# A change to a kernel

A Trainium2 kernel in Tile for eight cores. Each change is traced through the code before it is run; then its result is given, and at the end why.

## The inputs

From the reference program:

~~~python
D_MODEL = 1024
BATCH = 1
SEQ = 1024
DEPTH = 1
DEC_BATCH = 1
DEC_SEQ = 1024
PAST_LEN = 128
N_META = 16
GRID_W = 64
HEAD_DIM = 64
N_Q_HEADS = 8
N_KV_HEADS = 2
ATTN_WIDTH = N_Q_HEADS * HEAD_DIM
KV_WIDTH = N_KV_HEADS * HEAD_DIM
LRU_WIDTH = D_MODEL - ATTN_WIDTH
LRU_BLOCKS = 8
LRU_BLOCK_W = LRU_WIDTH // LRU_BLOCKS
IN_WIDTH = ATTN_WIDTH + 2 * KV_WIDTH + 2 * LRU_WIDTH
CONV_W = 4
CONV_LEFT = 2
LRU_C = 8.0
ROPE_AXIS_DIM = HEAD_DIM // 2
ROPE_THETA = 10000.0
Q_BLOCK = 128
FFN_HIDDEN = -(-8 * D_MODEL // (3 * 256)) * 256
EPS = 1e-6
kernel_name = "hymba_griffin_axial_gqa_encoder"
_drawn_inputs = setup_float32
def setup_float32(seed: int = 0) -> dict:
    key = jax.random.key(0)
    ks = jax.random.split(key, 24)
    f32 = jnp.float32
    nrm = lambda k, shape, scale: scale * jax.random.normal(k, shape, f32)
    gain = lambda k, shape: 1.0 + 0.02 * jax.random.normal(k, shape, f32)
    u = jax.random.uniform(ks[14], (DEPTH, 2, LRU_WIDTH), f32, minval=0.9, maxval=0.999)
    s = u ** (1.0 / LRU_C)
    lru_lam = jnp.log(s) - jnp.log1p(-s)
    return {
        "x_prompt": jax.random.normal(ks[0], (BATCH, SEQ, D_MODEL), f32),
        "x_sample": jax.random.normal(ks[1], (DEC_BATCH, DEC_SEQ, D_MODEL), f32),
        "meta_tokens": nrm(ks[2], (N_META, D_MODEL), 1.0),
        "norm_mix_g": gain(ks[3], (DEPTH, D_MODEL)),
        "w_in": nrm(ks[4], (DEPTH, D_MODEL, IN_WIDTH), D_MODEL ** -0.5),
        "q_norm_g": gain(ks[5], (DEPTH, HEAD_DIM)),
        "k_norm_g": gain(ks[6], (DEPTH, HEAD_DIM)),
        "conv_w": nrm(ks[7], (DEPTH, CONV_W, LRU_WIDTH), CONV_W ** -0.5),
        "conv_b": nrm(ks[8], (DEPTH, LRU_WIDTH), 0.01),
        "lru_w_a": nrm(ks[9], (DEPTH, 2, LRU_BLOCKS, LRU_BLOCK_W, LRU_BLOCK_W), LRU_BLOCK_W ** -0.5),
        "lru_b_a": nrm(ks[10], (DEPTH, 2, LRU_WIDTH), 0.01),
        "lru_w_x": nrm(ks[11], (DEPTH, 2, LRU_BLOCKS, LRU_BLOCK_W, LRU_BLOCK_W), LRU_BLOCK_W ** -0.5),
        "lru_b_x": nrm(ks[12], (DEPTH, 2, LRU_WIDTH), 0.01),
        "lru_lam": lru_lam,
        "attn_out_g": gain(ks[15], (DEPTH, ATTN_WIDTH)),
        "lru_out_g": gain(ks[16], (DEPTH, LRU_WIDTH)),
        "w_out": nrm(ks[17], (DEPTH, D_MODEL, D_MODEL), D_MODEL ** -0.5),
        "norm_ffn_g": gain(ks[18], (DEPTH, D_MODEL)),
        "w_gate_up": nrm(ks[19], (DEPTH, D_MODEL, 2 * FFN_HIDDEN), D_MODEL ** -0.5),
        "w_down": nrm(ks[20], (DEPTH, FFN_HIDDEN, D_MODEL), FFN_HIDDEN ** -0.5),
        "final_norm_g": gain(ks[21], (D_MODEL,)),
    }
def setup_float32(seed=0):
    import zlib
    import numpy as np
    out = dict(_drawn_inputs(seed))
    spreads = {}
    factors = {'q_norm_g': 4.66,
     'k_norm_g': 4.675,
     'lru_b_a': 21.95,
     'lru_b_x': 8.0,
     'attn_out_g': 14.993,
     'lru_out_g': 15.025,
     'norm_ffn_g': 5.18,
     'final_norm_g': 7.489}
    for name, (base, spread) in spreads.items():
        noise = np.random.default_rng([zlib.crc32(name.encode()), seed]).standard_normal(out[name].shape)
        drawn = base * np.exp(spread * noise) if base else spread * noise
        out[name] = __import__('jax').numpy.asarray(drawn.astype(out[name].dtype))
    for name, factor in factors.items():
        out[name] = (out[name] * factor).astype(out[name].dtype)
    return out
def setup_inputs():
    return {k: jnp.asarray(v).astype(jnp.bfloat16) for k, v in setup_float32(0).items()}
~~~

## The kernel

This version passes the check below. Parts that the changes do not touch are left out, as marked.

~~~python
import numpy as np
import concourse.bass as bass
from concourse import mybir
from concourse.libnrt import ArmIdentity
from concourse.replica_groups import get_dma_mask_from_physical
F32 = mybir.dt.float32
BF = mybir.dt.bfloat16
ACT = mybir.ActivationFunctionType
ALU = mybir.AluOpType
AX = mybir.AxisListType
EPS = 1e-6
D = 1024
# ... lines 13 to 17 left out
DEPTH = 3
# ... lines 19 to 21 left out
def _core_table():
# ... lines 23 to 26 left out
    ra = row[:, None] * freqs
# ... lines 28 to 37 left out
def kernel(tc, ins, outs):
    nc = tc.nc
    V, S, G, T, SY = nc.vector, nc.scalar, nc.gpsimd, nc.tensor, nc.sync
# ... lines 41 to 51 left out
    with es:
        cst = es.enter_context(tc.sbuf_pool(name="cst", bufs=1))
        wp = es.enter_context(tc.sbuf_pool(name="wp", bufs=1))
        keep = es.enter_context(tc.sbuf_pool(name="keep", bufs=1))
        pp = es.enter_context(tc.psum_pool(name="pp", bufs=1))
        def ps(tag, shape, dt=F32, name="ps"):
            return pp.tile(shape, dt, name=name, tag=tag, bufs={"A": 2, "B": 2, "M": 1, "O": 1, "F": 2}[tag])
        x_sb = keep.tile([128, 3, D], BF, name="x_sb")
        tab = cst.tile([128, TW], F32, name="tab")
        idf = cst.tile([128, 128], F32, name="idf")
        idb = cst.tile([128, 128], BF, name="idb")
# ... lines 63 to 67 left out
        S.dma_start(out=idf[:], in_=ident_d[:, :])
        S.dma_start(out=prow0[:], in_=ins["norm_mix_g"][0, :].rearrange("(k p) -> k p", p=128))
# ... lines 70 to 80 left out
        wring = []
        def dep(i, j):
            tc.add_manual_dep(i.ins, j.ins.name, mybir.DependencyInfo(mybir.DependencyClass.Sync, mybir.DependencyReason.DATA), reason="order")
        def wload(name, src, pool=None):
            t = wp.tile([128, 8, 256], BF, name=name, tag="w", bufs=NW) if pool is None else pool.tile([128, 8, 256], BF, name=name, tag="w2", bufs=NW2)
            i = SY.dma_start(out=t[:] if src.shape[1] == 8 else t[:].rearrange("p (k h) n -> p k (h n)", k=2), in_=src)
            wring.append(i)
            if len(wring) > DEPTH:
                dep(i, wring[-1 - DEPTH])
            return t
# ... lines 91 to 94 left out
        SY.dma_start(out=x_sb[0:16, 2, :], in_=ins["meta_tokens"][:, :])
        SY.dma_start(out=x_sb[16:17, 2, :], in_=xs[0][0, 0:1, :])
        SY.dma_start(out=x_sb[17:18, 2, :], in_=xs[1][0, 0:1, :])
        SY.dma_start(out=tab[:], in_=table[bass.ds(base, 128), :])
        SY.dma_start(out=gk[:], in_=ins["k_norm_g"][0, :].partition_broadcast(128))
        load_win(3)
        load_win(4)
        SY.dma_start(out=gq[:], in_=ins["q_norm_g"][0, :].partition_broadcast(128))
# ... lines 103 to 118 left out
        gusrc = ins["w_gate_up"][0].rearrange("(k p) (two n) -> p k two n", p=128, two=2)
# ... lines 120 to 123 left out
        wk = es.enter_context(tc.sbuf_pool(name="wk", bufs=1))
        was = contextlib.ExitStack()
        wa = was.enter_context(tc.sbuf_pool(name="wa", bufs=1))
        onesf = cst.tile([128, 128], F32, name="onesf")
# ... lines 128 to 131 left out
        warm = cst.tile([128, 1], F32, name="warm")
# ... lines 133 to 135 left out
        gffn, gao, glo = prm2[:, 0:8], prm2[:, 8:12], prm2[:, 12:16]
# ... lines 137 to 149 left out
        qT = [keep.tile([128, 8, 128], BF, name="qT%d" % s) for s in range(2)]
# ... lines 151 to 157 left out
        gl = wk.tile([128, 4, 256], BF, name="gl")
        glg = wk.tile([128, 4, 256], BF, name="glg")
# ... lines 160 to 163 left out
        ra = cst.tile([128, 2], F32, name="ra")
        rl = cst.tile([128, 2], F32, name="rl")
# ... lines 166 to 186 left out
        S.activation(out=warm[:], in_=onesf[:, 0:1], func=ACT.Exp)
        def pe_warm(n, tag="O", src=None):
            pw = ps(tag, [128, 512], name="pw")
            for _ in range(n):
                r = glg[:, 0:2, :] if src is None else src
                T.matmul(pw[:], lhsT=r.rearrange("p a b -> p (a b)")[:, 0:128] if src is None else idb[:], rhs=r, start=True, stop=True, skip_group_check=True)
        pe_warm(5)
        V.tensor_copy(out=idb[:], in_=idf[:])
        def xtr(s):
            n = 128 if s < 2 else NE
            pt = ps("A", [128, 8, 128], BF, name="xtp")
# ... lines 198 to 207 left out
        p0 = ps("M", [128, 8], BF, name="p0")
        T.transpose(p0[:, 0:8], prow0[:], idb[0:8, 0:8])
        V.tensor_copy(out=gmix[:], in_=p0[:, 0:8])
        def pkm(s):
            n = 128 if s < 2 else NE
            pk = ps("B" if s < 2 else "F", [128, 256], name="pk")
# ... lines 214 to 227 left out
        p1 = ps("M", [128, 44], BF, name="p1")
        T.transpose(p1[:], prow1[:], idb[0:44, 0:44])
# ... lines 230 to 233 left out
        V.tensor_copy(out=prm[:], in_=p1[:])
        V.scalar_tensor_tensor(out=e1[:], in0=lam, scalar=-1.0, in1=lam, op0=ALU.mult, op1=ALU.max)
        S.activation(out=e1[:], in_=e1[:], func=ACT.Exp, scale=-1.0)
        S.activation(out=e1[:], in_=e1[:], func=ACT.Ln, bias=onesf[:, 0:1])
        pe_warm(3)
# ... lines 239 to 250 left out
        for a in range(8):
            S.activation(out=dcv[:, a, :], in_=idb[:], func=ACT.Copy, scale=prm[:, a:a + 1])
        kev(0, pk0)
        kev(1, pk1)
        def plm(c):
            pl = ps("A", [128, TT], name="pl")
            for k in range(8):
                T.matmul(pl[:], lhsT=win[3 + c // 2][:, k, (c % 2) * 128:(c % 2) * 128 + 128], rhs=xT[:, k, :], start=(k == 0), stop=(k == 7))
# ... lines 259 to 271 left out
        def kchain(lo, hi):
            c0, c1, g = lo * 64, hi * 64, hi - lo
            V.tensor_tensor(out=ksq[:, c0:c1], in0=kf[:, c0:c1], in1=kf[:, c0:c1], op=ALU.mult)
            V.tensor_reduce(out=kss[:, lo:hi], in_=ksq[:, c0:c1].rearrange("p (a d) -> p a d", d=64), axis=AX.X, op=ALU.add)
# ... lines 276 to 278 left out
            if lo == 0:
# ... lines 280 to 282 left out
                V.tensor_tensor(out=kt1[:, c0:c1], in0=kt1[:, c0:c1], in1=kt2[:, c0:c1], op=ALU.add)
# ... lines 284 to 286 left out
            yield
# ... lines 288 to 292 left out
        pkt = ps("O", [128, 4, 128], BF, name="pkt")
        for a in range(4):
            T.transpose(pkt[:, a, :], krot[:, a, :], idb[:])
        kdone = V.tensor_copy(out=kv_mine[:, 0:512], in_=pkt[:].rearrange("p a t -> p (a t)"))
        dep(wring[-2], kdone)
        with tc.collective(replica_groups=GROUPS, shared_outs=[kv_all[:]], sems=1) as cc:
            i0 = cc.remote_dma_broadcast_einops(kv_all[:], kv_mine[:], remote_sem=cc.sems[0], repeat="R p f -> S p R f")
            cc.wait_inc(cc.sems[0], i0, acquire=[kv_all[:]])
        rtab(gq, CQ[:], SQ[:])
        prb = ps("M", [128, TT], name="prb")
        T.matmul(prb[:], lhsT=onesf[:], rhs=diag[:], start=True, stop=True)
        S.copy(out=Rb[:], in_=prb[:])
        for a in range(8, 16):
            S.activation(out=dcv[:, a, :], in_=idb[:], func=ACT.Copy, scale=prm[:, a:a + 1])
        S.activation(out=warm[:], in_=onesf[:, 0:1], func=ACT.Exp)
# ... lines 308 to 316 left out
        V.tensor_scalar(out=emt[:], in0=ext[:, :, 14:16], scalar1=is0, scalar2=None, op0=ALU.mult)
        V.tensor_scalar(out=epv[:, :, 0:4], in0=ext[:, :, 18:22], scalar1=not0, scalar2=None, op0=ALU.mult)
        def slab_rest(s, E):
            E.tensor_copy(out=slab[s][:, :, 2:18], in_=ext[:, :, 0:16])
            E.tensor_copy(out=slab[s][:, :, 18:19], in_=ext[:, :, 16 + s:17 + s])
            E.tensor_tensor(out=slab[s][:, :, 19:21], in0=epv[:, :, 2 * s:2 * s + 2], in1=emt[:], op=ALU.add)
            E.tensor_scalar(out=slab[s][:, :, 149:150], in0=ext[:, :, 22 + s:23 + s], scalar1=not7, scalar2=None, op0=ALU.mult)
        slab_rest(0, V)
        slab_rest(1, G)
        kmc = kchain(4, 6)
        next(kmc)
        wo = [load_k2("wo%d" % c, ins["w_out"][0, c * 256:(c + 1) * 256, :]) for c in range(4)]
        gu = [load_gu(j) for j in range(6)]
        def kmeta():
            pkm2 = ps("M", [128, 2, 16], BF, name="pkm")
            for a in range(2):
                T.transpose(pkm2[:, a, :], krot[0:16, 4 + a, :], idb[0:16, 0:16])
            V.tensor_copy(out=kT_m[:], in_=pkm2[:])
        QS = [{}, {}]
        def q_proj(s):
            pq = ps("O" if s == 0 else "F", [128, 512], name="pq")
            for k in range(8):
                for c in range(2):
                    T.matmul(pq[:, c * 256:(c + 1) * 256], lhsT=xT[:, k, s * 128:(s + 1) * 128], rhs=win[c][:, k, :], start=(k == 0 and c == 0), stop=(k == 7), skip_group_check=True)
            t1 = wa.tile([128, 8, 64], F32, name="qt1_%d" % s, tag="qs", bufs=4)
            t2 = wa.tile([128, 8, 64], F32, name="qt2_%d" % s, tag="qs", bufs=4)
            qn = wa.tile([128, 8, 64], F32, name="qn%d" % s, tag="qs", bufs=4)
            qrot = wa.tile([128, 8, 128], BF, name="qrot%d" % s, tag="qrot")
            qss = wa.tile([128, 8], F32, name="qss%d" % s)
            G.memset(qrot[:, :, 64:65], 0.0)
            p8 = pq[:].rearrange("p (h d) -> p h d", h=8)
            S.activation(out=t1[:], in_=p8, func=ACT.Square, scale=rx[:, s:s + 1])
            QS[s] = (t1, t2, qn, qrot, qss, p8)
        def q_stat(s):
            t1, t2, qn, qrot, qss, p8 = QS[s]
            V.tensor_reduce(out=qss[:], in_=t1[:], axis=AX.X, op=ALU.add)
            rsqrt(qss[:], qss[:], 1.0 / 64, 8)
            G.tensor_scalar(out=qss[:], in0=qss[:], scalar1=rx[:, s:s + 1], scalar2=None, op0=ALU.mult)
        def q_norm(s):
            t1, t2, qn, qrot, qss, p8 = QS[s]
            V.tensor_tensor(out=qn[:], in0=p8, in1=qss[:].unsqueeze(2).to_broadcast([128, 8, 64]), op=ALU.mult)
        def q_rope(s, E, E2):
            t1, t2, qn, qrot, qss, p8 = QS[s]
            q4 = qn[:].rearrange("p h (a e i) -> p h a e i", a=2, e=2)
            t4 = t2[:].rearrange("p h (a e i) -> p h a e i", a=2, e=2)
            s4 = SQ[:].rearrange("p (a e i) -> p a e i", a=2, e=2)
            E2.tensor_tensor(out=t1[:], in0=qn[:], in1=CQ[:].unsqueeze(1).to_broadcast([128, 8, 64]), op=ALU.mult)
            for hh in range(2):
                E.tensor_tensor(out=t4[:, :, :, hh, :], in0=q4[:, :, :, 1 - hh, :], in1=s4[:, :, hh, :].unsqueeze(1).to_broadcast([128, 8, 2, 16]), op=ALU.mult)
            E.tensor_tensor(out=t1[:], in0=t1[:], in1=t2[:], op=ALU.add)
            E.tensor_copy(out=qrot[:, :, 0:64], in_=t1[:])
            E2.tensor_tensor(out=qrot[:, :, 65:128], in0=t1[:, :, 0:63], in1=qrot[:, :, 0:63], op=ALU.subtract)
        def q_tr(s, tag="M"):
            qrot = QS[s][3]
            pqt = ps(tag, [128, 8, 128], BF, name="pqt")
            for hd in range(8):
                T.transpose(pqt[:, hd, :], qrot[:, hd, :], idb[:])
            if s:
                return lambda: V.tensor_copy(out=qT[s][:], in_=pqt[:])
            V.tensor_copy(out=qT[s][:], in_=pqt[:])
# ... lines 377 to 379 left out
        def lru_alloc(s):
            w = wa if s == 0 else wk
            L[s].update(
                cc=w.tile([128, 4, 147], BF, name="cc%d" % s),
                tr=(wk.tile([128, 4, 147], F32, name="tr_f", tag="hf", bufs=2), wk.tile([128, 4, 128], F32, name="tr_b", tag="hb", bufs=2)),
# ... lines 385 to 390 left out
                recv=keep.tile([128, 8, 16], F32, name="recv%d" % s))
            G.memset(L[s]["ta"][:], 0.0)
            G.memset(L[s]["tu"][:], 0.0)
        def conv(s, cp):
            pc = ps("F", [128, 2, 147], name="pc")
            for ci in range(2):
                c = cp * 2 + ci
                for j in range(4):
                    T.matmul(pc[:, ci, :], lhsT=dcv[:, j * 4 + c, :], rhs=slab[s][:, c, j:j + 147], start=(j == 0), stop=(j == 3), skip_group_check=True)
            for ci in range(2):
                c = cp * 2 + ci
                if s:
                    S.activation(out=L[s]["cc"][:, c, :], in_=pc[:, ci, :], func=ACT.Identity, bias=prm[:, 16 + c:17 + c])
                    continue
                V.tensor_scalar(out=L[s]["cc"][:, c, :], in0=pc[:, ci, :], scalar1=prm[:, 16 + c:17 + c], scalar2=None, op0=ALU.add)
        def gates(s, c, d, tag="F"):
            X = L[s]
            n, o = ((147, 0), (128, 19))[d]
            pgt = ps(tag, [128, 2, 147], name="pgt")
            for gi in range(2):
                T.matmul(pgt[:, gi, 0:n], lhsT=wbd[:, gi, d * 4 + c, :], rhs=X["cc"][:, c, o:147], start=True, stop=True, skip_group_check=True)
            for gi in range(2):
                bias = hba[:, gi * 8 + d * 4 + c:gi * 8 + d * 4 + c + 1]
                dst = (X["tr"], X["ti"])[gi][d][:, c, :]
                kw = dict(accum_out=X["sumt"][:, 4 * d + c:4 * d + c + 1]) if gi == 0 else {}
                S.activation(out=dst, in_=pgt[:, gi, 0:n], func=ACT.Tanh, bias=bias, scale=0.5, **kw)
        def lru_a(s, d):
            X = L[s]
            n = (147, 128)[d]
            for c in range(4):
                S.activation(out=X["a"][d][:, c, 0:n], in_=X["tr"][d][:, c, :], func=ACT.Exp, bias=sh[:, 4 * d + c:4 * d + c + 1], scale=sh[:, 4 * d + c:4 * d + c + 1])
        def lru_ac(s, d, c):
            X = L[s]
            n = (147, 128)[d]
            S.activation(out=X["a"][d][:, c, 0:n], in_=X["tr"][d][:, c, :], func=ACT.Exp, bias=sh[:, 4 * d + c:4 * d + c + 1], scale=sh[:, 4 * d + c:4 * d + c + 1])
        def lru_sum(s):
            X = L[s]
            V.tensor_reduce(out=X["msum"][:], in_=X["tr"][0][:, :, 0:19], axis=AX.X, op=ALU.add)
            V.tensor_tensor(out=X["sumt"][:, 0:4], in0=X["sumt"][:, 0:4], in1=X["msum"][:], op=ALU.subtract)
            V.tensor_tensor(out=X["sumt"][:], in0=X["sumt"][:], in1=sh[:], op=ALU.mult)
            V.tensor_tensor(out=X["sumt"][:], in0=X["sumt"][:], in1=s64[:], op=ALU.add)
            S.activation(out=X["pay"][:, 0:8], in_=X["sumt"][:], func=ACT.Exp)
        def lru_ti(s, d):
            X = L[s]
            n = (147, 128)[d]
            V.tensor_scalar(out=X["ti"][d][:], in0=X["ti"][d][:], scalar1=1.0, scalar2=None, op0=ALU.add)
            V.tensor_tensor(out=X["ti"][d][:], in0=X["ti"][d][:], in1=X["cc"][:, :, 147 - n:147], op=ALU.mult)
        def lru_om_a(s, d):
            X = L[s]
            n = (147, 128)[d]
            a = X["a"][d]
            om = wk.tile([128, 4, 147], F32, name="om", tag="om", bufs=2)
            V.scalar_tensor_tensor(out=om[:, :, 0:n], in0=a[:, :, 0:n], scalar=-1.0, in1=a[:, :, 0:n], op0=ALU.mult, op1=ALU.mult)
            V.tensor_scalar(out=om[:, :, 0:n], in0=om[:, :, 0:n], scalar1=1.0, scalar2=0.0, op0=ALU.add, op1=ALU.max)
            return om
        def lru_om_b(s, d, om):
            n = (147, 128)[d]
            mu = wk.tile([128, 4, 147], BF, name="mu", tag="mu", bufs=2)
            S.activation(out=mu[:, :, 0:n], in_=om[:, :, 0:n], func=ACT.Sqrt)
            L[s]["mu%d" % d] = mu
        def lru_scan(s, d):
            X = L[s]
            n = (147, 128)[d]
            a, u = X["a"][d], X["u"][d]
            if d == 0:
                G.memset(a[:, :, 0:1], 0.0)
                G.memset(a[:, :, 18:19], 0.0)
            else:
                G.memset(a[:, :, 128:129], 0.0)
            V.tensor_tensor(out=u[:, :, 0:n], in0=X["mu%d" % d][:, :, 0:n], in1=X["ti"][d][:], op=ALU.mult)
            if d == 0:
                V.memset(u[:, :, 18:19], 0.0)
                h_f = wk.tile([128, 4, 147], F32, name="h_f", tag="hf", bufs=2)
                V.tensor_tensor_scan(flat(h_f), flat(a), flat(u), 0.0, ALU.mult, ALU.add)
                V.tensor_copy(out=X["pay"][:, 8:12], in_=h_f[:, :, 146])
                V.tensor_copy(out=X["tu"][:, 0, :, 0], in_=h_f[:, :, 15])
            else:
                G.memset(u[:, :, 128:129], 0.0)
                h_b = wk.tile([128, 4, 129], F32, name="h_b", tag="hb", bufs=2)
                V.tensor_tensor_scan(flat(h_b)[:, ::-1], flat(a)[:, ::-1], flat(u)[:, ::-1], 0.0, ALU.mult, ALU.add)
                V.tensor_copy(out=X["pay"][:, 12:16], in_=h_b[:, :, 0])
        def lru_send(s):
            X = L[s]
            with tc.collective(replica_groups=GROUPS, shared_outs=[X["recv"][:]], sems=1) as cc:
                i0 = cc.remote_dma_broadcast_einops(X["recv"][:], X["pay"][:], remote_sem=cc.sems[0], repeat="R p f -> S p R f")
                cc.wait_inc(cc.sems[0], i0, acquire=[X["recv"][:]])
        def lru_fold(s):
            X = L[s]
            ta, tu = X["ta"], X["tu"]
            tf = wk.tile([128, 2, 4, 9], F32, name="tf%d" % s)
            rv = X["recv"][:].rearrange("p r (w d c) -> p r w d c", w=2, d=2)
            for d in range(2):
                for w, dst in ((0, ta), (1, tu)):
                    src = rv[:, :, w, d, :] if d == 0 else rv[:, ::-1, w, d, :]
                    V.tensor_copy(out=dst[:, d, :, 1:9], in_=src.rearrange("p r c -> p c r"))
            V.tensor_tensor_scan(tf[:].rearrange("p d c j -> p (d c j)"), ta[:].rearrange("p d c j -> p (d c j)"), tu[:].rearrange("p d c j -> p (d c j)"), 0.0, ALU.mult, ALU.add)
            sel = wk.tile([128, 2, 4, 8], F32, name="sel%d" % s)
            V.tensor_tensor(out=sel[:], in0=tf[:, :, :, 0:8], in1=tab[:, 132:148].rearrange("p (d j) -> p d j", d=2).unsqueeze(2).to_broadcast([128, 2, 4, 8]), op=ALU.mult)
            cy = wk.tile([128, 2, 4], F32, name="cy%d" % s)
            V.tensor_reduce(out=cy[:], in_=sel[:], axis=AX.X, op=ALU.add)
            V.tensor_copy(out=X["u"][0][:, :, 18], in_=cy[:, 0, :])
            V.tensor_copy(out=X["u"][1][:, :, 128], in_=cy[:, 1, :])
        def lru_scan2(s, d):
            X = L[s]
            a, u = X["a"][d], X["u"][d]
            g = wk.tile([128, 4, (147, 129)[d]], BF, name="g_%d%d" % (d, s), tag="g_%d" % d)
            sl = slice(None) if d == 0 else slice(None, None, -1)
            V.tensor_tensor_scan(flat(g)[:, sl], flat(a)[:, sl], flat(u)[:, sl], 0.0, ALU.mult, ALU.add)
            X["g%d" % d] = g
        def lru_y(s):
            X = L[s]
            g_f, g_b = X["g0"], X["g1"]
            y = wk.tile([128, 4, 128], BF, name="y%d" % s, tag="y")
            ts = slice(s * 128, s * 128 + 128)
            V.tensor_tensor(out=g_b[:, :, 0:128], in0=g_f[:, :, 19:147], in1=g_b[:, :, 0:128], op=ALU.add)
            V.tensor_tensor(out=y[:], in0=g_b[:, :, 0:128], in1=gl[:, :, ts], op=ALU.mult)
            V.tensor_tensor(out=yg[:, s], in0=g_b[:, :, 0:128], in1=glg[:, :, ts], op=ALU.mult)
            V.tensor_tensor(out=y[:], in0=y[:], in1=y[:], op=ALU.mult)
            X["y"] = y
        def lru_rl(s):
            pss = ps("M", [128, 1], name="pss")
            for c in range(4):
                T.matmul(pss[:], lhsT=L[s]["y"][:, c, :], rhs=onesb[:], start=(c == 0), stop=(c == 3))
            V.tensor_scalar(out=rl[:, s:s + 1], in0=pss[:], scalar1=0.25 / 512, scalar2=EPS, op0=ALU.mult, op1=ALU.add)
            G.tensor_tensor(out=rl[:, s:s + 1], in0=rl[:, s:s + 1], in1=mhalf[:, 0:1], op=ALU.pow)
            G.tensor_scalar(out=rl[:, s:s + 1], in0=rl[:, s:s + 1], scalar1=0.5, scalar2=None, op0=ALU.mult)
        AT = [{}, {}]
        def att_alloc(s):
            AT[s] = dict(mx=wk.tile([128, 8, 2], F32, name="mx%d" % s), mxm=wk.tile([128, 8], F32, name="mxm%d" % s),
                         mz=wk.tile([128, 8, 65], BF, name="mz%d" % s, tag="mz"), onat=wk.tile([128, 512], BF, name="onat", tag="onat"))
            G.memset(AT[s]["mz"][:], 0.0)
        def att_meta(s):
            pm = ps("M", [128, 8, 16], name="pmeta")
            for hd in range(8):
                T.matmul(pm[:, hd, :], lhsT=qT[s][:, hd, :], rhs=kT_m[:, hd // 4, :], start=(hd == 0), stop=True, skip_group_check=True)
            return lambda: V.tensor_reduce(out=AT[s]["mxm"][:], in_=pm[:], axis=AX.X, op=ALU.max, negate=True)
        def att_nat(s, hd, half):
            kc = (s * 2 + hd // 4) * 128
            pn = ps("A", [128, 512], name="pn")
# ... lines 530 to 543 stand in the diff
            n = 128 if t else 16
            pst = ps("B", [128, 512], name="pst")
            lk = kv_all[:, t - 1, kc:kc + 128] if t else kT_m[:, v, :]
            T.matmul(pst[0:n, :], lhsT=lk, rhs=qT[s][:, 4 * v:4 * v + 4, :].rearrange("p h t -> p (h t)"), start=True, stop=True)
            pT = wk.tile([128, 512], BF, name="pT", tag="pT", bufs=4)
            S.activation(out=pT[0:n, :], in_=pst[0:n, :], func=ACT.Exp, scale=0.125)
            return pT
        def att_pv(s, v, t, pT):
            n = 128 if t else 16
            vc = 512 + (s * 2 + v) * 65
            vv = kv_all[:, t - 1, vc:vc + 65] if t else V_m[:, v, :]
            if t == 0:
                AT[s][v] = ps("O", [128, 4, 65], name="po")
            for hd in range(4):
                T.matmul(AT[s][v][:, hd, :], lhsT=pT[0:n, hd * 128:(hd + 1) * 128], rhs=vv, start=(t == 0 and hd == 0), stop=(t == 8), skip_group_check=True)
        def att_o(s, v):
            X = AT[s]
            po = X[v]
            rs = wk.tile([128, 4], F32, name="rs", tag="rs", bufs=2)
            V.reciprocal(out=rs[:], in_=po[:, :, 64])
            V.tensor_tensor(out=X["onat"][:, v * 256:(v + 1) * 256].rearrange("p (h d) -> p h d", h=4), in0=po[:, :, 0:64], in1=rs[:].unsqueeze(2).to_broadcast([128, 4, 64]), op=ALU.mult)
        def att_tr(s, v):
            onat = AT[s]["onat"]
            vs = slice(v * 256, v * 256 + 256)
            S.activation(out=junk[:, vs], in_=onat[:, vs], func=ACT.Square, accum_out=ssa[:, s, v:v + 1])
            pot = ps("M", [128, 2, 128], BF, name="pot")
            for k in range(2):
                T.transpose(pot[:, k, :], onat[:, (2 * v + k) * 128:(2 * v + k + 1) * 128], idb[:])
            V.tensor_tensor(out=oT[:, 2 * v:2 * v + 2, s, :], in0=pot[:], in1=gao[:, 2 * v:2 * v + 2].unsqueeze(2).to_broadcast([128, 2, 128]), op=ALU.mult)
        def att_ra(s):
            V.tensor_tensor(out=ra[:, s:s + 1], in0=ssa[:, s, 0:1], in1=ssa[:, s, 1:2], op=ALU.add)
            rsqrt(ra[:, s:s + 1], ra[:, s:s + 1], 1.0 / 512, 1)
        def wo_mm(s, part, half):
            hs = slice(half * 512, half * 512 + 512)
            po = ps("AB"[part], [128, 512], name="p_o")
# ... lines 579 to 586 stand in the diff
            V.tensor_tensor(out=rf[:, s:s + 1], in0=ssh[:, s, 0:1], in1=ssh[:, s, 1:2], op=ALU.add)
            rsqrt(rf[:, s:s + 1], rf[:, s:s + 1], 1.0 / D, 1)
        def ffn_in_b(s):
            x2 = wk.tile([128, D], BF, name="x2", tag="x2")
            pt = ps("M", [128, 8, 128], BF, name="x2p")
            for hf in range(2):
                V.tensor_scalar(out=x2[:, hf * 512:hf * 512 + 512], in0=h[:, s, hf * 512:hf * 512 + 512], scalar1=rf[:, s:s + 1], scalar2=None, op0=ALU.mult)
                for k in range(4 * hf, 4 * hf + 4):
                    T.transpose(pt[:, k, :], x2[:, k * 128:(k + 1) * 128], idb[:])
            for hf in range(2):
                V.tensor_tensor(out=x2T[:, s, 4 * hf:4 * hf + 4], in0=pt[:, 4 * hf:4 * hf + 4, :], in1=gffn[:, 4 * hf:4 * hf + 4].unsqueeze(2).to_broadcast([128, 4, 128]), op=ALU.mult)
        def nstep(pend, nat, s):
            if pend:
                pend.pop(0)()
            if nat:
                pend.append(att_nat(s, *nat.pop(0)))
        lru_alloc(0)
        lru_alloc(1)
        q_proj(0)
        conv(0, 0)
        q_stat(0)
        conv(0, 1)
        V.tensor_scalar(out=hba[:], in0=prm[:, 20:36], scalar1=0.5, scalar2=None, op0=ALU.mult)
        V.tensor_scalar(out=e2[:], in0=lam, scalar1=-1.0, scalar2=0.0, op0=ALU.mult, op1=ALU.max)
        V.tensor_tensor(out=e1[:], in0=e1[:], in1=e2[:], op=ALU.add)
        V.tensor_scalar(out=sh[:], in0=e1[:], scalar1=-4.0, scalar2=None, op0=ALU.mult)
        V.tensor_scalar(out=s64[:], in0=sh[:], scalar1=128.0, scalar2=None, op0=ALU.mult)
        for _ in kmc:
            pass
        p2 = ps("M", [128, 16], BF, name="p2")
        T.transpose(p2[:], prow2[:], idb[0:16, 0:16])
        V.tensor_copy(out=prm2[:], in_=p2[:])
        def gate_gen():
            for c in range(4):
                pg = ps("B", [128, 256], name="pg")
                for k in range(8):
                    T.matmul(pg[:], lhsT=win[5 + c // 2][:, k, (c % 2) * 128:(c % 2) * 128 + 128], rhs=xT[:, k, 0:256], start=(k == 0), stop=(k == 7))
                gx = wa.tile([128, 256], BF, name="gx%d" % c, tag="gx", bufs=4)
                V.tensor_tensor(out=gx[:], in0=pg[:], in1=Rb[:, 0:256], op=ALU.mult)
                GX.append(gx)
                yield
        GX = []
        gg = gate_gen()
        idx = 0
        for d in range(2):
            for c in range(4):
                gates(0, c, d)
                if idx == 0:
                    q_norm(0)
# ... lines 636 to 642 stand in the diff
        q_tr(0)
        lru_a(0, 0)
        lru_a(0, 1)
# ... lines 646 to 654 stand in the diff
            for t in range(9):
                pts[t] = att_st(s, v, t)
                if t >= 2:
                    att_pv(s, v, t - 2, pts.pop(t - 2))
                hook(t)
# ... lines 660 to 730 stand in the diff
        dn = [load_k2("dn%d" % j, ins["w_down"][0, j * 256:(j + 1) * 256, :]) for j in range(11)]
        actT = [keep.tile([128, 22, 128], BF, name="actT0", tag="actT")]
        def gu_group(s, j, pf, i, two, w):
            for k in range(8):
                T.matmul(pf[:, i, two, :], lhsT=w[two][:, k, i * 128:i * 128 + 128], rhs=x2T[:, s, k, :], start=(k == 0), stop=(k == 7), skip_group_check=True)
        def gu_fin(s, j, pf, pool):
            th = pool.tile([128, 2, 128], F32, name="th", tag="th", bufs=2)
            tg = pool.tile([128, 2, 128], F32, name="tg", tag="tg", bufs=2)
            S.activation(out=th[:], in_=pf[:, :, 0, :], func=ACT.Tanh, scale=0.5)
            def fin():
                V.scalar_tensor_tensor(out=tg[:], in0=th[:], scalar=1.0, in1=pf[:, :, 0, :], op0=ALU.add, op1=ALU.mult)
                V.tensor_tensor(out=actT[s][:, 2 * j:2 * j + 2, :], in0=tg[:], in1=pf[:, :, 1, :], op=ALU.mult)
            return fin
        def filler():
            s = 1
            order = [(hd, hf) for hd in range(8) for hf in range(2)]
# ... lines 747 to 756 stand in the diff
                    c, d = seq.pop(0)
# ... lines 758 to 770 stand in the diff
            def hk0(t):
                if t == 0:
                    lru_ti(s, 1)
                else:
                    nstep(fs, order, s)
# ... lines 776 to 789 stand in the diff
                    lru_scan(s, 0)
                if t == 3:
                    lru_scan(s, 1)
                    lru_send(s)
                if t == 5:
                    att_tr(s, 0)
            yield from att_loop(s, 1, hk1)
            yield
            att_o(s, 1)
            yield
            lru_fold(s)
            att_tr(s, 1)
            att_ra(s)
            yield
            a = wo_mm(s, 0, 0)
            lru_scan2(s, 0)
            yield
            a()
            a = wo_mm(s, 0, 1)
            yield
            a()
            lru_scan2(s, 1)
            yield
            lru_y(s)
            yield
            yield
            lru_rl(s)
            a = wo_mm(s, 1, 0)
            yield
            a()
            a = wo_mm(s, 1, 1)
            yield
            a()
# ... lines 823 to 840 stand in the diff
                i = q if s == 0 else f1order[q // 2] * 2 + q % 2
                for half in range(2):
                    T.matmul(pd[half][:], lhsT=actT[s][:, i, :], rhs=dn[i // 2][:, (i % 2) * 4 + half * 2:(i % 2) * 4 + half * 2 + 2, :], start=(q == 0), stop=(q == 21))
                if q % 2 == 1:
                    between()
            return pd
        gfin = wp2.tile([128, D], BF, name="gfin")
        SY.dma_start(out=gfin[:], in_=ins["final_norm_g"][:].partition_broadcast(128))
        dpool = es.enter_context(tc.tile_pool(name="yd", bufs=1, space=bass.MemoryType.DRAM))
        arms = {a.logical: a for a in (ArmIdentity(k, n=128) for k in range(128))}
        def fin_math(s, pd):
            hh = [slice(half * 512, half * 512 + 512) for half in range(2)]
            for half in range(2):
                V.scalar_tensor_tensor(out=h[:, s, hh[half]], in0=pd[half][:], scalar=0.5, in1=h[:, s, hh[half]], op0=ALU.mult, op1=ALU.add)
                S.activation(out=junk[:, hh[half]], in_=h[:, s, hh[half]], func=ACT.Square, accum_out=ssf[:, s, half:half + 1])
            V.tensor_tensor(out=h[:, s, hh[0]], in0=h[:, s, hh[0]], in1=gfin[:, hh[0]], op=ALU.mult)
            V.tensor_tensor(out=rfin[:, s:s + 1], in0=ssf[:, s, 0:1], in1=ssf[:, s, 1:2], op=ALU.add)
            rsqrt(rfin[:, s:s + 1], rfin[:, s:s + 1], 1.0 / D, 1)
            V.tensor_tensor(out=h[:, s, hh[1]], in0=h[:, s, hh[1]], in1=gfin[:, hh[1]], op=ALU.mult)
            ym[s] = wp2.tile([128, D], BF, name="ym%d" % s, tag="ym", bufs=2)
            V.tensor_scalar(out=ym[s][:], in0=h[:, s, :], scalar1=rfin[:, s:s + 1], scalar2=None, op0=ALU.mult)
        def fin_send(s):
# ... lines 863 to 874 left out
            with tc.If(pid == 0):
                SY.dma_start(out=outs[s][0, 128:1024, :], in_=yd[128:1024, :])
                S.dma_start(out=outs[s][0, 0:128, :], in_=ym[s][:])
        def tail():
            s = 1
            hh = [slice(half * 512, half * 512 + 512) for half in range(2)]
            pd = [ps("A", [128, 512], name="pd1") for _ in range(2)]
            pay = [wp2.tile([128, 514], BF, name="pay_%d" % half) for half in range(2)]
            own = wp2.tile([128, D], BF, name="ym1", tag="ym", bufs=2)
            hg = [wk.tile([128, 512], F32, name="hg%d" % half, tag="om", bufs=2) for half in range(2)]
            got = [keep.tile([128, 8, 514], BF, name="got1", tag="kv"), [wp.tile([128, 8, 256], BF, name="got0_%d" % i, tag="w", bufs=NW) for i in range(2)]]
# ... lines 886 to 899 left out
            for half in range(2):
                for q in range(22):
                    i = f1order[q // 2] * 2 + q % 2
                    T.matmul(pd[half][:], lhsT=actT[s][:, i, :], rhs=dn[i // 2][:, (i % 2) * 4 + half * 2:(i % 2) * 4 + half * 2 + 2, :], start=(q == 0), stop=(q == 21))
                V.scalar_tensor_tensor(out=h[:, s, hh[half]], in0=pd[half][:], scalar=0.5, in1=h[:, s, hh[half]], op0=ALU.mult, op1=ALU.add)
                S.activation(out=junk[:, hh[half]], in_=h[:, s, hh[half]], func=ACT.Square, accum_out=ssf[:, s, half:half + 1])
                if half:
                    V.tensor_tensor(out=hg[1][:], in0=h[:, s, hh[1]], in1=gfin[:, hh[1]], op=ALU.mult)
                    V.tensor_tensor(out=rfin[:, s:s + 1], in0=ssf[:, s, 0:1], in1=ssf[:, s, 1:2], op=ALU.add)
# ... lines 909 to 917 left out
                    V.tensor_copy(out=pay[0][:, 0:512], in_=hg[0][:])
                    send(0, [t[:] for t in got[1]])
            with tc.If(pid == 0):
                o3 = outs[s][0, :, :].rearrange("(r p) d -> p r d", p=128)
                S.dma_start(out=outs[s][0, 0:128, :], in_=own[:])
                SY.dma_start(out=o3[:, 1:8, 512:1024], in_=got[0][:, 1:8, 0:512])
                rr = wp2.tile([128, 8], F32, name="rr")
                V.tensor_tensor(out=rr[:, 1:8], in0=got[0][:, 1:8, 512], in1=got[0][:, 1:8, 513], op=ALU.add)
                for r in range(1, 8):
                    V.tensor_scalar(out=g0[r // 4][:, r % 4, :], in0=g0[r // 4][:, r % 4, :], scalar1=rr[:, r:r + 1], scalar2=None, op0=ALU.mult)
                    if r == 3:
                        S.dma_start(out=o3[:, 1:4, 0:512], in_=g0[0][:, 1:4, :])
                SY.dma_start(out=o3[:, 4:8, 0:512], in_=g0[1])
        pd = down(0, None, None, lambda: next(fl, None))
        for _ in fl:
# ... lines 933 to 940 stand in the diff
        for jj in range(11):
            j = f1order[jj]
            pf = ps("BF"[jj % 2], [128, 2, 2, 128], name="pf1")
            for i in range(2):
# ... lines 945 to 951 stand in the diff
~~~

## The check

Each version is built for the chip and then run in the instruction-level simulator with its race detector on. The run must end, and the outputs must be finite and agree with the reference within bounds. A version can fail by a data race, a semaphore race, a deadlock, NaN or inf, wrong values, a read of memory that it has not written, or a refusal by the build. The simulator fills memory that was never written with NaN and refuses most reads of bytes that still belong to an earlier tile. Tile gives a tile its slot at its first write; tiles of one tag take their slots in the order in which the code first writes them, while other ready work may be reordered; a deadlock over slots is found when the kernel is built. The race detector takes semaphore waits and drains, with what follows from them, as order. Queue order serves between TensorE's matmuls and transposes, except in the row-tile case below; on another engine it does not order a compute instruction's write after an earlier compute instruction's read, whatever the distance. It also counts as data races, when nothing orders them, two engines on one PSUM bank and 32-partition quadrant, reads included; two matmuls from different row tiles of one tiling mode into one bank and quadrant; and two Pool instructions in which different Q7 cores both read or both write the same 16 partitions, the cores being counted from each operand's start partition. A wait on an engine's compute instruction covers its earlier compute instructions. Most reads of SBUF or PSUM bytes last written under another tensor's name are refused, padding included.

## Change 1, to the kernel above

~~~diff
--- before.py
+++ after.py
@@ -530,14 +530,18 @@
             T.matmul(pn[:], lhsT=qT[s][:, hd, :], rhs=kv_all[:, half * 4:half * 4 + 4, kc:kc + 128], start=True, stop=True)
             return lambda: V.tensor_reduce(out=AT[s]["mx"][:, hd, half:half + 1], in_=pn[:], axis=AX.X, op=ALU.max, negate=True)
         def att_mz(s, v):
+            att_mz_a(s, v)()
+        def att_mz_a(s, v):
             X = AT[s]
             hs = slice(4 * v, 4 * v + 4)
             V.tensor_tensor(out=X["mx"][:, hs, 0], in0=X["mx"][:, hs, 0], in1=X["mx"][:, hs, 1], op=ALU.min)
             V.tensor_tensor(out=X["mz"][:, hs, 64], in0=X["mx"][:, hs, 0], in1=X["mxm"][:, hs], op=ALU.min)
-            pmt = ps("M", [65, 4, 128], name="pmt")
-            for hd in range(4):
-                T.matmul(pmt[:, hd, :], lhsT=X["mz"][:, 4 * v + hd, :], rhs=idb[:], start=(hd == 0), stop=True, skip_group_check=True)
-            S.copy(out=qT[s][64:65, hs, :], in_=pmt[64:65, :, :])
+            def fin():
+                pmt = ps("M", [65, 4, 128], name="pmt")
+                for hd in range(4):
+                    T.matmul(pmt[:, hd, :], lhsT=X["mz"][:, 4 * v + hd, :], rhs=idb[:], start=(hd == 0), stop=True, skip_group_check=True)
+                S.copy(out=qT[s][64:65, hs, :], in_=pmt[64:65, :, :])
+            return fin
         def att_st(s, v, t):
             X = AT[s]
             kc = (s * 2 + v) * 128
@@ -579,8 +583,8 @@
             for k in range(4):
                 T.matmul(po[:], lhsT=yg[:, s, k, :] if part else oT[:, k, s, :], rhs=wo_ap(4 * part + k, half), start=(k == 0), stop=(k == 3))
             def fin():
-                V.scalar_tensor_tensor(out=h[:, s, hs], in0=po[:], scalar=(rl if part else ra)[:, s:s + 1], in1=(h if part else x_sb)[:, s, hs], op0=ALU.mult, op1=ALU.add)
-                if part:
+                V.scalar_tensor_tensor(out=h[:, s, hs], in0=po[:], scalar=(rl if part else ra)[:, s:s + 1], in1=(h if part == s else x_sb)[:, s, hs], op0=ALU.mult, op1=ALU.add)
+                if part == s:
                     S.activation(out=junk[:, hs], in_=h[:, s, hs], func=ACT.Square, accum_out=ssh[:, s, half:half + 1])
             return fin
         def ffn_in_a(s):
@@ -636,7 +640,7 @@
                     q_rope(0, V, G)
                 if idx == 1:
                     kmeta()
-                if idx > 3:
+                if idx in (4, 5):
                     next(gg)
                 idx += 1
         att_alloc(0)
@@ -646,9 +650,24 @@
         fm = att_meta(0)
         nat = [(hd, hf) for hd in range(8) for hf in range(2)]
         pend = [att_nat(0, *nat.pop(0)), att_nat(0, *nat.pop(0))]
+        next(gg)
+        next(gg)
         fm()
+        lru_ti(0, 0)
+        om0 = lru_om_a(0, 0)
+        lru_ti(0, 1)
+        om1 = lru_om_a(0, 1)
+        lru_sum(0)
+        lru_om_b(0, 0, om0)
+        lru_om_b(0, 1, om1)
+        for gx, c in zip(GX, range(4)):
+            S.activation(out=gl[:, c, :], in_=gx[:], func=ACT.Gelu_apprx_tanh)
+        S.activation(out=warm[:], in_=onesf[:, 0:1], func=ACT.Exp)
+        for c in range(4):
+            G.tensor_scalar(out=glg[:, c, :], in0=gl[:, c, :], scalar1=glo[:, c:c + 1], scalar2=None, op0=ALU.mult)
         while len(nat) > 6:
             nstep(pend, nat, 0)
+        q_proj(1)
         att_mz(0, 0)
         def att_loop(s, v, hook, wait=None):
             pts = {}
@@ -660,71 +679,59 @@
                 yield
             att_pv(s, v, 7, pts.pop(7))
             att_pv(s, v, 8, pts.pop(8))
-        OM = {}
         def hook0(t):
             if t == 0:
-                lru_ti(0, 0)
+                lru_scan(0, 0)
             if t == 1:
-                OM[0] = lru_om_a(0, 0)
-            if t == 2:
-                lru_ti(0, 1)
-                lru_sum(0)
-            if t == 3:
-                OM[1] = lru_om_a(0, 1)
-            if t > 3:
+                lru_scan(0, 1)
+                lru_send(0)
+            if t > 1:
                 nstep(pend, nat, 0)
+            if t == 5:
+                conv(1, 0)
         for _ in att_loop(0, 0, hook0):
             pass
+        nstep(pend, nat, 0)
+        gates(1, 0, 0, "B")
+        gates(1, 1, 0, "B")
         while pend:
             nstep(pend, nat, 0)
-        lru_om_b(0, 0, OM[0])
-        lru_om_b(0, 1, OM[1])
-        q_proj(1)
-        conv(1, 0)
-        for gx, c in zip(GX, range(4)):
-            S.activation(out=gl[:, c, :], in_=gx[:], func=ACT.Gelu_apprx_tanh)
         att_mz(0, 1)
-        S.activation(out=warm[:], in_=onesf[:, 0:1], func=ACT.Exp)
-        lru_scan(0, 0)
-        lru_scan(0, 1)
-        lru_send(0)
         att_o(0, 0)
-        pe_warm(4, "A", gl[:, 0:2, :])
         q_stat(1)
-        for c in range(4):
-            G.tensor_scalar(out=glg[:, c, :], in0=gl[:, c, :], scalar1=glo[:, c:c + 1], scalar2=None, op0=ALU.mult)
-        WO = []
         def hook1(t):
-            if t == 1:
+            if t == 2:
                 att_tr(0, 0)
+                lru_fold(0)
             if t == 3:
-                q_norm(1)
-                q_rope(1, G, G)
+                lru_scan2(0, 0)
             if t == 5:
-                lru_fold(0)
-                lru_scan2(0, 0)
+                lru_scan2(0, 1)
             if t == 7:
-                lru_scan2(0, 1)
+                lru_y(0)
         for _ in att_loop(0, 1, hook1):
             pass
+        lru_rl(0)
         att_o(0, 1)
-        lru_y(0)
-        conv(1, 1)
+        WO = [wo_mm(0, 1, 0), wo_mm(0, 1, 1)]
+        WO.pop(0)()
         att_tr(0, 1)
         att_ra(0)
-        lru_rl(0)
-        WO = [wo_mm(0, 0, 0), wo_mm(0, 0, 1), wo_mm(0, 1, 0), wo_mm(0, 1, 1)]
+        WO.pop(0)()
+        q_norm(1)
+        q_rope(1, G, G)
+        conv(1, 1)
+        WO = [wo_mm(0, 0, 0), wo_mm(0, 0, 1)]
         for f in WO:
             f()
-        gates(1, 0, 0, "B")
-        gates(1, 1, 0, "B")
-        qtr1 = q_tr(1, "O")
         att_alloc(1)
         ffn_in_a(0)
-        pe_warm(4, "F", gl[:, 0:2, :])
+        gates(1, 2, 0, "B")
+        gates(1, 3, 0, "B")
+        pe_warm(8, "F", gl[:, 0:2, :])
         x2T = keep.tile([128, 2, 8, 128], BF, name="x2T", tag="xT")
         ffn_in_b(0)
-        qtr1()
+        q_tr(1, "O")()
         was.close()
         wp2 = es.enter_context(tc.sbuf_pool(name="wp2", bufs=1, reuse_waits="tile"))
         gu += [load_gu(j, "", wp2) for j in range(6, 9)] + [load_gu(j) for j in range(9, 11)]
@@ -747,10 +754,9 @@
             fm = att_meta(s)
             fs = [att_nat(s, *order.pop(0)), att_nat(s, *order.pop(0))]
             om = {}
-            gates(s, 2, 0, "B")
             yield
             fm()
-            seq = [(3, 0), (0, 1), (1, 1), (2, 1), (3, 1)]
+            seq = [(0, 1), (1, 1), (2, 1), (3, 1)]
             for i in range(8):
                 nstep(fs, order, s)
                 if seq:
@@ -758,13 +764,12 @@
                     gates(s, c, d, "B")
                 else:
                     for c in (0, 1):
-                        lru_ac(s, (i - 5) // 2, 2 * ((i - 5) % 2) + c)
+                        lru_ac(s, (i - 4) // 2, 2 * ((i - 4) % 2) + c)
                 if i == 7:
-                    att_mz(s, 0)
+                    mzb = att_mz_a(s, 0)
                 yield
-            for c in (2, 3):
-                lru_ac(s, 1, c)
             lru_ti(s, 0)
+            mzb()
             yield
             om[0] = lru_om_a(s, 0)
             yield
@@ -776,14 +781,16 @@
             yield from att_loop(s, 0, hk0)
             while fs:
                 nstep(fs, order, s)
-            att_mz(s, 1)
-            yield
+            mzb = att_mz_a(s, 1)
             om[1] = lru_om_a(s, 1)
             lru_sum(s)
             yield
+            mzb()
             lru_om_b(s, 0, om[0])
             lru_om_b(s, 1, om[1])
+            yield
             att_o(s, 0)
+            yield
             yield
             def hk1(t):
                 if t == 1:
@@ -823,18 +830,22 @@
             ffn_in_a(s)
             yield
             yield
+            yield
             ffn_in_b(s)
             yield
         fl = filler()
+        gfs = []
         for j in range(11):
             pf = ps("F", [128, 2, 2, 128], name="pf")
             for i in range(2):
                 for two in range(2):
                     gu_group(0, j, pf, i, two, gu[j])
                     if i + two == 2:
-                        gf = gu_fin(0, j, pf, wk)
+                        gfs.append(gu_fin(0, j, pf, wk))
                     next(fl, None)
-            gf()
+                    if (i, two) == (0, 1) and gfs:
+                        gfs.pop(0)()
+        gfs.pop(0)()
         def down(s, pool, gfin, between=lambda: None):
             pd = [ps("A", [128, 512], name="pd") for _ in range(2)]
             for q in range(22):
@@ -933,8 +944,16 @@
             pass
         actT.append(keep.tile([128, 22, 128], BF, name="actT1", tag="actT"))
         gus = {j: gu[j] for j in range(11)}
-        rl_pools = [None, wp2, wp2, wp2, wp2, wp2, wp2, None, None, None, None, wp2]
-        for q in range(5, -1, -1):
+        gkv = keep.tile([128, 3, 8, 256], BF, name="gkv", tag="kv")
+        gus[5], gus[4] = [], []
+        for i, (q, two) in enumerate(((5, 0), (5, 1), (4, 0))):
+            ins_ = SY.dma_start(out=gkv[:, i], in_=gusrc[:, :, two, q * 256:(q + 1) * 256])
+            wring.append(ins_)
+            dep(ins_, wring[-1 - DEPTH])
+            gus[q].append(gkv[:, i])
+        gus[4].append(wload("gur4_1", gusrc[:, :, 1, 4 * 256:5 * 256], None))
+        rl_pools = [wp2] * 6 + [None] * 2
+        for q in range(3, -1, -1):
             gus[q] = [wload("gur%d_%d" % (q, two), gusrc[:, :, two, q * 256:(q + 1) * 256], rl_pools.pop(0)) for two in range(2)]
         f1order = [6, 7, 8, 9, 10, 5, 4, 3, 2, 1, 0]
         ym = [None, None]
@@ -945,7 +964,7 @@
                 for two in range(2):
                     gu_group(1, j, pf, i, two, gus[j])
             gu_fin(1, j, pf, wk)()
-            if jj == 8:
+            if jj == 4:
                 fin_math(0, pd)
         fin_send(0)
         tail()
~~~

### Trace

1. Hunks in order.
- `att_mz` is split: `att_mz_a` does the two V min operations and returns `fin` (tag "M", ACT copy into `qT` row 64).
- `wo_mm`: `part == s` now chooses between `h` and `x_sb`, and gates the square into `ssh`.
- Gate loop: `gg` advances at idx 4 and 5, then twice more after the first `att_nat` pair.
- The `lru_ti`/`om`/`sum` block, Gelu, `glg` and `q_proj(1)` move before attention 0. The scans, `lru_send(0)` and `conv(1, 0)` go into `hook0`. Gates (1,0,0) and (1,1,0) follow it.
- `hook1` takes fold, scan2 and `lru_y`. The output projection of s=0 runs part 1 first.
- Filler: the `seq` list and `lru_ac` indices change, `mzb` is deferred, yields are added.
- `gfs` defers the FFN finish.
- `gkv` (tag "kv") holds three weight tiles, and `rl_pools` is recut. `fin_math` moves to jj 4.

2. `wo_mm` values. For s=0, part 1 runs first: `1 == 0` is false, so `in1` is `x_sb` and both halves of `h[:, 0]` get their first write. Part 0 then has `0 == 0`, reads `h`, and writes `ssh`. For s=1 the filler runs part 0 then part 1, and 1 == 1 picks `h`. Every half is squared once, after its second addend. `rl` comes from `lru_rl(0)` and `yg[:, 0]` from `lru_y(0)` at t=7, both earlier in the code; `ra` comes from `att_ra(0)` before the part 0 finishes.

3. Gate generator. Two advances in the loop plus two later give four entries in `GX`, with "gx" bufs 4. `zip(GX, range(4))` therefore covers all of `gl`. `glo` lies in `prm2`, written from `p2` earlier. "B" has two slots and each `pg` is read before the yield. `pmeta` holds the one "M" slot until `fm()`; only "A" and "B" are used meanwhile.

4. Are all maxima ready before each `mz`? `nat` holds 14 after the first two. The while loop runs 8 times, giving 8 reduces, heads 0 to 3, before `att_mz(0, 0)`. `hook0` at t=2..8 makes 7 steps: six with new matmuls, then one plain pop, leaving one. The explicit `nstep` takes it. 8+7+1=16, so heads 4 to 7 are done before `att_mz(0, 1)`. In the filler, i=0..7 runs 8 reduces before `att_mz_a(s, 0)`, and `while fs` drains before `att_mz_a(s, 1)`. `mzb()` stands before each following `att_loop`, so row 64 of `qT[1]` is in place for `att_st`.

5. Recurrence order for s=0. `lru_a` for both directions precedes `lru_om_a`; `om` and `mu` have two slots for two tiles. `lru_sum` writes `pay[:, 0:8]`, the scans write 8:16, then `lru_send`. Fold (t=2), scan2 (t=3, t=5) and `lru_y` (t=7) keep data order. The G memsets of `a` columns follow V reads of `a` on another engine; Tile emits those semaphores.

6. Slots of "hf". First writes are `tr_f` of s=0, `h_f` of s=0 (hook0 t=0), `tr_f` of s=1 (gates after the loop), `h_f` of s=1. The third needs slot one, whose last readers `lru_a` and `lru_sum` precede it. "hb" runs the same way. Could another tile of s=1, such as `ti`, share a slot with something `lru_scan2(0, ...)` still reads, now that gates (1,0,0) precede it? The allocations of `a`, `u` and `ti` are left out; nothing printed shows such sharing.

7. PSUM tag "F" with the early `q_proj(1)`. `pq` holds one slot until `q_norm(1)` after attention 0. Meanwhile `conv(1, 0)` takes the other slot and its ACT reads free it; gates use "B". `conv(1, 1)` follows `q_norm(1)`. One slot sufficed throughout. "qs" has 4 slots: `t1_0`, `qn0`, `t2_0`, `t1_1`, and `qn1`/`t2_1` take slots released by `q_rope(0)`. `qrot` of s=1 is memset after `q_tr(0)` read the first.

8. Banks in the tail of s=0: two `wo_mm` part 1 tiles fill "B" and both finish before gates (1,2,0). Two part 0 tiles fill "A" after the last `pn` was reduced. `q_tr(1, "O")()` takes a slot freed by `att_o`, and copies at once, before `was.close()`.

9. Gates of s=1. c=0,1 of direction 0 read `cc` from `conv(1, 0)` in hook0 t=5; c=2,3 come after `conv(1, 1)`. `seq` then has four backward entries for i=0..3. `lru_ac` at i=4,5,6,7 gives (0; 0,1), (0; 2,3), (1; 0,1), (1; 2,3). All eight are covered, and the removed trailing loop is not missed.

10. `gfs`. `i + two == 2` holds only at (1,1). At j=0, (0,1), the list is empty and skipped. At j+1, (0,1), the finish of j runs, freeing its "F" bank before `pf` of j+2. The filler uses no "F". The last finish runs after the loop, so `actT[0]` is complete before `down`.

11. `gkv` space and order. 3·8·256·2 = 12288 bytes; `att_pv` indexes `kv_all` to 512+260=772 columns, so 8·772·2 = 12352 bytes if `kv_all` carries the tag "kv" (its allocation is left out). `gkv` fits. Its first write stands after the filler is drained, so every `kv_all` reader is earlier. `got1` follows in the same slot after j=5 and 4, which precede `tail()`. `gkv[:, i]` is [128, 8, 256], matching both the source and `w[two][:, k, ...]`. gus[5] gets two entries, gus[4] one plus `gur4_1`.

12. Rings. `rl_pools` has 8 entries for 4·2 loads. The six `w2` loads follow the last use of `gu` 6 to 8, first in `f1order`; previously seven were there. "w" takes 3 instead of 5 ahead of `got0`. Each load waits on work earlier in the code, so no cycle on SY appears.

13. `fin_math(0, pd)` at jj 4: `pd` and `gfin` are ready since before the loop, and the "A" banks are just released sooner for `tail`.

14. Weighing. No fault was found. The riskiest new access is the weight DMA into the "kv" slot, closed by its place after `for _ in fl:` and before `tail()`. Residual doubt is the hidden sharing in step 6. The forecast is a pass.

Verdict before the run: it passes the check (chance of passing: 85 in 100).

### Result

The version passed the check.

## Why change 1 passed

A near version produced NaN or inf:

~~~text
concourse.bass_interp.WorkerFailure: Worker process crashed during simulation: 1 (exit code 1), 2 (exit code 1), 3 (exit code 1), 4 (exit code 1), 5 (exit code 1), 6 (exit code 1), 7 (exit code 1), 8 (exit code 1)
Worker 1 raised bass_rust.NonfiniteError: h_196 has 138 nan elements, 0.2105712890625%
(The other workers' errors are in this exception's `raised`, and on stderr.)
~~~

From that version to this one:

~~~diff
--- before.py
+++ after.py
@@ -729,5 +729,5 @@
         gates(1, 2, 0, "B")
         gates(1, 3, 0, "B")
-        pe_warm(6, "F", h[:, 0, 0:256].bitcast(BF).rearrange("p (a b) -> p a b", a=2))
+        pe_warm(8, "F", gl[:, 0:2, :])
         x2T = keep.tile([128, 2, 8, 128], BF, name="x2T", tag="xT")
         ffn_in_b(0)
~~~

The weakest place is the warm-up call in the fifth hunk. `pe_warm` results are never used, but its operand is still read and must be finite bf16.

`pe_warm(8, "F", gl[:, 0:2, :])` reads a tile declared BF. Its columns c=0 and c=1 were written by the `Gelu_apprx_tanh` loop of the fourth hunk, after all four `gg` advances had filled `GX`. So [128, 2, 256] gives 512 finite columns matching `pw`.

The near version passed `h[:, 0, 0:256].bitcast(BF)`. `h` is read there as pairs of bf16, so an fp32 tile (implied by 256 columns becoming 512). Half of the values are then low halves of fp32 numbers, whose bits are arbitrary, and 8 of them land in the bf16 exponent. The message counts 138 NaN at 0.2105712890625%, that is of 65536 = 128·512 elements, the size of that view. Of 32768 low halves about 1 in 256, so 128, should have an all-ones exponent; 138 is close.

The message names `h_196` but no instruction; the two versions differ in this call alone, and the call writes nothing to `h`, so the refused read is this matmul's. The deciding rule is in the code and message: fp32 bits viewed as bf16 need not be finite. The NaN goes only into `pw`, which nothing reads, so it would spoil no output (not run).

On a chip. No chip run of this version is shown, and a pass in the simulator leaves that open.

The trace in hindsight. The forecast was right, but no step looks at `pe_warm`; step 1 leaves the changed call out, so what the near version broke was never tested. Steps 3 (four `GX` entries) and 4 (8+7+1=16 reduces) carried the result.

Step 12 is false in "Each load waits on work earlier in the code": the step itself puts the `w2` loads behind the uses of gu 6 to 8 by `gu_group(1, j, ...)`, which stand after the loads. No cycle forms, since those matmuls need tiles already loaded and come first in `f1order`.

Step 6 (allocations of `a`, `u`, `ti`), step 11 (the tag of `kv_all`) and step 12 (`NW2`) rest on left-out lines; the pass settles them for this run.

To carry over. When a change alters the operand of a throwaway warm-up matmul, check that operand's dtype, shape and finiteness like any other; an fp32 tile bitcast to bf16 exposes low halves that can be NaN.
